# A change to a kernel

A Trainium2 kernel in raw Bass for eight cores. Each change is traced through the code before it is run; then its result is given, and at the end why.

## The inputs

From the reference program:

~~~python
D_MODEL = 1024
BATCH = 4
SEQ = 4096
DEPTH = 1
N_META = 16
CONV_WIDTH = D_MODEL
CONV_KERNEL = 31
POOL_WIDTH = D_MODEL
POOL_WINDOWS = (2, 4, 8, 16)
N_POOL_GROUPS = len(POOL_WINDOWS)
POOL_GROUP_DIM = POOL_WIDTH // N_POOL_GROUPS
N_BRANCHES = 2
D_FF = int(math.ceil(8 * D_MODEL / 3 / 256) * 256)
D_IN = 2 * CONV_WIDTH + POOL_WIDTH + N_BRANCHES * D_MODEL
RMS_EPS = 1e-6
LN_EPS = 1e-5
kernel_name = "hybrid_conv_pool_gated_encoder_block"
def setup_inputs(seed: int = 0) -> dict:
    key = jax.random.key(seed)
    ks = jax.random.split(key, 24)
    f32 = jnp.float32
    L, D = DEPTH, D_MODEL
    def nrm(k, shape, fan_in):
        return jax.random.normal(k, shape, f32) * (fan_in ** -0.5)
    def gain(k, shape):
        return 1.0 + 0.05 * jax.random.normal(k, shape, f32)
    return {
        "x": jax.random.normal(ks[0], (BATCH, SEQ, D), f32),
        "meta_tokens": jax.random.normal(ks[1], (N_META, D), f32),
        "g_mix": gain(ks[2], (L, D)),
        "w_in": nrm(ks[3], (L, D, D_IN), D),
        "b_gate": 0.02 * jax.random.normal(ks[4], (L, N_BRANCHES * D), f32),
        "w_dw": nrm(ks[5], (L, CONV_KERNEL, CONV_WIDTH), CONV_KERNEL),
        "b_dw": 0.02 * jax.random.normal(ks[6], (L, CONV_WIDTH), f32),
        "ln_g": gain(ks[7], (L, CONV_WIDTH)),
        "ln_b": 0.02 * jax.random.normal(ks[8], (L, CONV_WIDTH), f32),
        "w_conv_out": nrm(ks[9], (L, CONV_WIDTH, D), CONV_WIDTH),
        "w_pool": nrm(ks[10], (L, N_POOL_GROUPS, POOL_GROUP_DIM, POOL_GROUP_DIM), POOL_GROUP_DIM),
        "pool_scale": gain(ks[11], (L, POOL_WIDTH)),
        "w_pool_out": nrm(ks[12], (L, POOL_WIDTH, D), POOL_WIDTH),
        "w_o": nrm(ks[13], (L, D, D), D),
        "g_ffn": gain(ks[14], (L, D)),
        "w_ffn_gate": nrm(ks[15], (L, D, D_FF), D),
        "w_ffn_up": nrm(ks[16], (L, D, D_FF), D),
        "w_ffn_down": nrm(ks[17], (L, D_FF, D), D_FF),
        "g_final": gain(ks[18], (D,)),
    }
~~~

## The kernel

This version passes the check below. Parts that the changes do not touch are left out, as marked.

~~~python
import collections
import numpy as np
import concourse.bass as bass
import concourse.mybir as mybir
from concourse.bass_utils import run_bass_kernel_spmd
F32 = mybir.dt.float32
BF16 = mybir.dt.bfloat16
ALU = mybir.AluOpType
AF = mybir.ActivationFunctionType
D = 1024
KC = 8
SEQ = 4096
BATCH = 4
NMETA = 16
DFF = 2816
NFC = DFF // 128
NCORES = 8
TOK = 2048
TT = 512
NB = TOK // TT
HALO = 15
NPC = 5
PW = 416
EXT = NPC * PW
HE = EXT // 2
HP = PW // 2
NG = 16
KW = 31
WINS = (2, 4, 8, 16)
RMS_EPS = 1e-6
LN_EPS = 1e-5
NSLOT = 9
NZT = 21
PIECES = ((0, 256), (256, 256), (512, 256), (768, 416), (1184, 448), (1632, 448))
NX = len(PIECES)
RW = TOK // 2 + 12
RWP = 1040
HALVES = ((0, 1024), (1024, 1024))
S_W = 1040
FD_PARTS = ((0, 0, TT), (1, 0, TT), (2, 0, TT), (3, 0, 256), (3, 256, 256))
(PC_BGA, PC_BGB, PC_PSC, PC_GMIX, PC_GFFN, PC_GFIN) = range(0, 48, 8)
PC_BDW, PC_LNG, PC_LNB = 48, 64, 80
PC_COLS = 96
START = """q00 q01 q03 q02 a00 a01 a02 a03 S0 q11 n00 q10 n01 a10 q12 q13 a11 a12 t00 a13 t02 S1 t01 q23 n10 t03
# ... lines 45 to 48 left out
REACH = {0: (HALO // 2 - 1, PIECES[0][1]), NX - 1: (0, HALO + TOK + 7 - PIECES[-1][0])}
def window_steps(c):
    return max(1, WINS[c // 2].bit_length() - 1 + (WINS[c // 2] > 2))
def rix(g):
    return g % 2 + (4 if g // 2 == KC - 1 else 2 * (g // 2 % 2))
class Plan:
# ... lines 55 to 68 left out
    def put(self, *name):
        self.order.append(name)
    def pump(self, n):
        for _ in range(n):
            if self.bg:
                self.step(self.bg.popleft())
# ... lines 75 to 106 left out
    def load(self, n=1):
        for _ in range(n):
            if self.nld < len(self.weights):
                self.put("ld", self.nld)
                self.nld += 1
    def release(self, *names):
        for n in names:
            self.freed.append(n)
            self.load()
# ... lines 116 to 150 left out
    def windows_done(self, c):
        while ("w", c, 1, window_steps(c) - 1) in self.bg:
            self.step(self.bg.popleft())
    def vg(self, c):
        for p in range(NPC):
            self.put("vg", c, p)
            if p == 2:
                self.put("ao", c, 0)
            self.pump(1)
        self.put("ao", c, 1)
        self.release(f"gate{c}", f"val{c}")
    def conv(self, c):
        self.windows_done(c)
        for g in (2 * c, 2 * c + 1):
            for h in range(2):
                self.put("cv", g, h)
            self.put("acc", g)
            self.pump(1)
            if g + 4 < NG:
                self.put("cw", g + 4)
    def ztile(self, key):
        i, by = self.zfree.popleft()
        self.z[key] = i
        self.zfrom[key] = by
        return i
# ... lines 176 to 188 left out
        self.ztile("po3")
# ... lines 190 to 249 left out
    def gate(self, n, c, b):
        self.ztile((n, c, b))
        self.put(n, c, b)
    def pooled(self, c, b):
        while not self.zfree:
            self.pump(1)
        self.gate("B", c, b)
        self.put("P", c, b)
        self.pump(1)
    def merge(self, c, b):
        self.put("C", c, b)
        for n in "AB":
            self.zfree.append((self.z[n, c, b], ("C", c, b)))
    def fold(self, g):
        for ki in range(2):
            for h in range(2):
                self.put("fold", g, ki, h)
        if g == 1:
            self.zfree.append((self.z["po3"], ("fold", 1, 1, 1)))
            self.release("wpl1", "po2")
        else:
            self.release(f"wpl{g}", f"po{2 * g}", f"po{2 * g + 1}")
        self.pump(2)
    def stage_ffn(self):
# ... lines 274 to 301 left out
                self.put("wfd", j - 2)
        for b in range(3):
            self.put("h2", b)
        for n in range(len(FD_PARTS)):
            for c in range(KC):
                self.put("fd", n, c)
                if c == 1 and n > 0:
                    self.put("sp", n - 1)
                if c == (4 if n == 4 else 3) and n > 0:
                    self.put("on", n - 1)
                    if n == 1:
                        self.put("h2", 3)
        self.put("sp", 4)
        self.put("on", 4)
    def tiles_of(self, name):
        k = name[0]
        if k == "t":
            return [(name, [f"pool{name[2]}"])]
        if k == "vg":
            return [(("gt",) + name[1:], [f"gate{name[1]}"]), (("vl",) + name[1:], [f"val{name[1]}"])]
        if k in "AB":
            return [(name, [f"g{k}{name[1]}"])]
        if k == "C":
            return [(name, [f"co{name[1]}"])]
        if k == "fold":
            g = name[1]
            return [(name, [f"wpl{g}", f"po{2 * g}", f"po{2 * g + 1}"])]
        if k == "lnst":
            return [(("lm", name[1]), []), (("lq", name[1]), [])]
        if k == "wo":
            return [(name, [f"wo{name[2]}"])]
        if k == "gu":
            return [(("fg",) + name[1:], [f"fg{name[1]}"]), (("fu",) + name[1:], [f"fu{name[1]}"])]
        if k in ("S", "cv", "P", "rs", "fd", "sp"):
            return [(name, [])]
        return []
    def count(self):
        self.nth = {}
        kinds = collections.Counter()
        self.tile, self.bank, self.before, self.final = {}, {}, {}, {}
        had = {}
        ring = 0
        for name in self.order:
            kinds[name[0]] += 1
            self.nth[name] = kinds[name[0]]
            for key, weights in self.tiles_of(name):
                self.tile[key] = len(self.tile) + 1
                for w in weights:
                    self.final[w] = self.tile[key]
                if key[0] in ("S", "rs", "sp") or key in (("lm", 0), ("lq", 0)):
                    continue
                self.bank[key] = ring % 6
                self.before[key] = had.get(ring % 6)
                had[ring % 6] = key
                ring += 1
        self.slot, self.loads = {}, {}
        used = collections.Counter()
        where = list(range(NSLOT)) + [None] * len(self.weights)
        for n, w in enumerate(self.weights):
            s = n if n < NSLOT else self.slot[self.freed[n - NSLOT]]
            used[s] += 1
            self.slot[w] = s
            self.loads[w] = 16 * used[s]
class Queue:
    def __init__(self, engine):
        self.engine = engine
        self.passed = {}
    def wait_ge(self, sem, value):
        if value > self.passed.get(id(sem), 0):
            self.passed[id(sem)] = value
            self.engine.wait_ge(sem, value)
def build_nc():
    nc = bass.Bass("TRN2", target_bir_lowering=False)
    plan = Plan()
    nth, tile, z = plan.nth, plan.tile, plan.z
    def din(name, shape, dt=F32):
        return nc.dram_tensor(name, list(shape), dt, kind="ExternalInput")
# ... lines 379 to 389 left out
    ic_d = din("invc", [128, 32])
    cw_d = din("cw", [NG, 128, 512])
    pm_d = din("pmask", [128, 128])
    out_d = nc.dram_tensor("out", [NB, 128, KC * TT], F32, kind="ExternalOutput")
    r_d = nc.dram_tensor("rd", [2 * NB, TT], F32, kind="Internal")
    h1_d = nc.dram_tensor("h1d", [NB, 128, KC * TT], F32, kind="Internal")
    a_d = nc.dram_tensor("ad", [KC, 128, 2, HE], BF16, kind="Internal")
    top = nc.sbuf_top
    cur = [(nc.sbuf_base + 63) // 64 * 64]
    def at(name, shape, dt, off):
        t = nc.alloc_sbuf_tensor_at(name, list(shape), dt, offset=off)
        assert off + int(np.prod(shape[1:])) * mybir.dt.size(dt) <= top, (name, off, top)
        return t
    def reserve(nbytes):
        off = cur[0]
        cur[0] += (nbytes + 63) // 64 * 64
        assert cur[0] <= top, (cur[0], top)
        return off
    def alloc(name, shape, dt):
        return at(name, shape, dt, reserve(int(np.prod(shape[1:])) * mybir.dt.size(dt)))
    pc = alloc("pc_s", [128, PC_COLS], F32)
    ones = alloc("ones_s", [128, 128], F32)
    invc = alloc("invc_s", [128, 32], F32)
# ... lines 413 to 417 left out
    oB = reserve(KC * EXT * 4)
# ... lines 419 to 421 left out
    oZ = reserve(NZT * 2048)
# ... lines 423 to 435 left out
    pmask = at("pmask_s", [128, 128], F32, oW + 8192)
# ... lines 437 to 448 left out
    po3 = at("po3t", [128, 1024], BF16, oZ + z["po3"] * 2048)
    h1b = [at(f"h1b{i}", [128, KC, TT], F32, o) for i, o in enumerate((oM, oM + 16384, oZ + 16384, oW))]
    sq1 = [at(f"sq1_{i}", [128, TT], F32, oZ + i * 2048) for i in range(3)]
    ac1 = [at(f"ac1_{i}", [128, TT], F32, oZ + 6144 + i * 2048) for i in range(2)]
    sgf = [at(f"sgf{i}", [128, TT], F32, oZ + 10240 + i * 2048) for i in range(3)]
    vT = at("vT", [128, KC, TOK], BF16, oA)
    foff = [oM + i * 4096 for i in range(8)] + [oW + i * 4096 for i in range(4)] + \
           [oB + i * 4096 for i in range(10)]
    fT = [at(f"fT{j}", [128, TOK], BF16, foff[j]) for j in range(NFC)]
    FDB = NFC * 128 * 2
    fdoff = [oB + 40960 + i * FDB for i in range(4)] + [oZ + 16384 + i * FDB for i in range(4)]
    rq = [at(f"rq{i}", [128, 128], F32, oZ + 38912 + i * 512) for i in range(2)]
    rb = at("rb", [128, TT], F32, oZ + 38912 + 1024)
    wfd = [at(f"wfd{c}", [128, NFC, 128], BF16, fdoff[c]) for c in range(KC)]
    h2b = [at(f"h2b{i}", [128, KC, TT], F32, o) for i, o in enumerate((oA, oA + 16384, oS))]
    ps = [nc.alloc_psum_tensor(f"ps{i}", [128, 512], F32) for i in range(8)]
    sem = nc.alloc_semaphore
    d_x = [sem(f"d_x{i}") for i in range(NX)]
    d_pc, d_invc, d_pmask, d_po3, d_out = (sem(f"d_{n}") for n in ("pc", "invc", "pmask", "po3", "out"))
    d_slot = [sem(f"d_slot{i}") for i in range(NSLOT)]
    d_cw = [sem(f"d_cw{i}") for i in range(4)]
    d_ad = [sem(f"d_ad{i}") for i in range(4)]
# ... lines 471 to 473 left out
    d_h1 = [sem(f"d_h1{b}") for b in range(NB)]
    d_fd = [sem(f"d_fd{c}") for c in range(KC)]
    d_h2 = [sem(f"d_h2{i}") for i in range(3)]
    d_r = [sem("d_rstore"), sem("d_rload")]
    t_done = sem("t_done")
    a_sqx, a_rstd, a_psb, a_sg, a_conv, a_tanh, a_ln, a_silu, a_weff, a_sqh, a_rsh, a_gate, a_sqo, a_rso, a_take = (
        sem(f"a_{n}") for n in ("sqx", "rstd", "psb", "sg", "conv", "tanh", "ln", "silu", "weff", "sqh", "rsh", "gate",
                                "sqo", "rso", "take"))
    v_const, v_sqx, v_u, v_hb, v_win, v_a, v_acc, v_ln, v_weff, v_pool, v_merge, v_h1, v_v, v_f, v_h2, v_sumo, v_out = (
        sem(f"v_{n}") for n in ("const", "sqx", "u", "hb", "win", "a", "acc", "ln", "weff", "pool", "merge", "h1", "v",
                                "f", "h2", "sumo", "out"))
    g_sub, g_wps, g_sumh = (sem(f"g_{n}") for n in ("sub", "wps", "sumh"))
    e_rms, e_ln = eps[:, 0:1], eps[:, 1:2]
    def pcc(col, c):
        return pc[:, col + c:col + c + 1]
    def par(ap):
        return ap.rearrange("p (e x) -> p e x", e=2)
    def alt(ap):
        return ap.rearrange("p (x e) -> p e x", e=2)
    def w(name, k):
        return (po3 if name == "po3" else slot[plan.slot[name]])[:, k * 128:(k + 1) * 128]
    def wps(g, km):
        return slot[plan.slot[f"wpl{g}"]][:, km * 512:km * 512 + 256]
    def bank(key):
        if key in (("lm", 0), ("lq", 0)):
            return ps[6 if key[0] == "lm" else 7]
        return ps[plan.bank[key]]
    def normed(p, i):
        return 4 * nth["n", p, i // 4] - 3 + i % 4
    def full(p):
        return 4 * max(nth["n", p, 0], nth["n", p, 1])
    def adds_x(p, i):
        return nth["a", p, i] + sum(1 for q in (("q", 0, 2), ("q", 0, 3)) if plan.order.index(q) < plan.order.index(("a", p, i)))
    def squares_x(p, h):
        return nth["q", p, h] - sum(1 for q in (("q", 0, 2), ("q", 0, 3)) if plan.order.index(q) < plan.order.index(("q", p, h)))
    def reach(p):
        lo, hi = REACH.get(p, (0, PIECES[p][1]))
        return lo, hi, hi - lo
    W_AT = {}
# ... lines 513 to 516 left out
    def windows(c):
        return W_AT["w", c, 1, window_steps(c) - 1]
    def ln_at(h, g):
        n = 4
        for t in plan.order:
            if t[0] == "ln":
                n += (2 if t == ("ln", 1, 0) else 0) + (1 if t[2] in far(t[1]) else 2)
                if t == ("ln", h, g):
                    return n
    def far(h):
        return [g for g in range(NG) if (g % 3 if h else g % 2)]
    LN_ALL = max(ln_at(1, g) for g in range(NG))
    def sumh(b, c):
        return 7 * b + c
    def sumo(n, c):
        return 7 * n + c
    def acc_at(g, h, s):
        return 2 * g - 1 + s if g < NG - 2 else 2 * (NG - 3) + 4 * (g - NG + 2) + 2 * h + s + 1
    ACC_ALL = acc_at(NG - 1, 1, 1)
# ... lines 536 to 560 left out
            return v_f, nth[("gu",) + key[1:]]
        if k == "fd":
            return v_h2, nth[key]
    TANH = {}
    for t in plan.order:
        if t[0] in "AB":
            TANH[t] = len(TANH) + 1
    def z_free(key):
        by = plan.zfrom[key]
        if by is None:
            return v_acc, ACC_ALL
        if by[0] == "C":
            return v_merge, 2 * nth[by]
        if by[0] == "ln":
            return v_ln, ln_at(1, NG - 1) if by[1] else ln_at(0, NG - 1)
        if by[0] == "lncopy":
            return v_ln, ln_at(0, NG - 1) + 2
        return t_done, tile[by]
    def u_cols(b):
        x0 = (HALO + b % 2) // 2 + (b // 2) * TT
        return lambda k: uT[:, k, 1 - b % 2, x0:x0 + TT]
    def tensor(e):
        q = Queue(e)
        def empty(key):
            if plan.before[key] is not None:
                s, v = freed(plan.before[key])
                q.wait_ge(s, v)
        def loaded(name):
            if name == "po3":
                q.wait_ge(d_po3, 16)
            else:
                q.wait_ge(d_slot[plan.slot[name]], plan.loads[name])
        def chain(out, pairs):
            for i, (lhsT, rhs) in enumerate(pairs):
                m = e.matmul(out, lhsT=lhsT, rhs=rhs, start=i == 0, stop=i == len(pairs) - 1)
            m.then_inc(t_done, 1)
        def chain_of(out, pair):
            for i in range(KC):
                lhsT, rhs = pair(i)
                m = e.matmul(out, lhsT=lhsT, rhs=rhs, start=i == 0, stop=i == KC - 1)
            m.then_inc(t_done, 1)
        for t in plan.order:
# ... lines 603 to 616 left out
                def pair(i):
                    q.wait_ge(v_u, normed(p, i))
                    return w(f"pool{c}", i), uT[:, i, :, (o + lo) // 2:(o + hi) // 2]
# ... lines 620 to 649 left out
                def pair(i):
                    q.wait_ge(a_weff if c < 4 else v_weff, i + 1)
                    return weff[:, i, c * 128:(c + 1) * 128], mT[:, i, b % 2, (b // 2) * TT:(b // 2 + 1) * TT]
# ... lines 653 to 657 left out
                def pair(i):
                    q.wait_ge(d_rg[b // 2][i], 32)
                    return w(f"co{c}", i), actT[i][b]
# ... lines 661 to 683 left out
                def pair(i):
                    q.wait_ge(v_merge, 2 * nth["C", i, b])
                    return w(f"wo{c}", i), mrg[i][b]
# ... lines 687 to 693 left out
            elif k == "gu":
                _, j, b = t
                tok = slice(b * TT, (b + 1) * TT)
                for key, name in ((("fg", j, b), f"fg{j}"), (("fu", j, b), f"fu{j}")):
                    loaded(name)
                    empty(key)
                    def pair(i):
                        q.wait_ge(v_v, KC * b + i + 1)
                        return w(name, i), vT[:, i, tok]
                    chain_of(bank(key)[:], pair)
            elif k == "fd":
                _, n, c = t
                b, o, m = FD_PARTS[n]
                q.wait_ge(d_fd[c], 16)
                q.wait_ge(v_f, nth["gu", NFC - 1, b])
                empty(t)
                chain(bank(t)[:, 0:m], [(wfd[c][:, j, :], fT[j][:, b * TT + o:b * TT + o + m]) for j in range(NFC)])
            elif k == "sp":
                n = t[1]
                m = FD_PARTS[n][2]
                if n < 4:
                    q.wait_ge(v_sumo, sumo(n, 7))
                    q.wait_ge(a_rso, max(2 * n - 1, 0))
                    for j in range(4):
                        i = e.matmul(ps[6][32 * j:32 * j + 32, 0:m // 4], lhsT=ones[:, 0:32],
                                     rhs=ac1[n % 2][:, j * m // 4:(j + 1) * m // 4], start=True, stop=True,
                                     tile_position=(0, 32 * j))
                    i.then_inc(t_done, 1)
                else:
                    q.wait_ge(a_rso, 2 * n - 1)
                    q.wait_ge(v_sumo, sumo(n, 6))
                    e.matmul(ps[6][:, 0:m], lhsT=ones[:], rhs=ac1[n % 2][:, 0:m], start=True, stop=False)
                    q.wait_ge(a_sqo, KC * len(FD_PARTS))
                    e.matmul(ps[6][:, 0:m], lhsT=ones[:], rhs=sq1[(KC - 1) % 3][:, 0:m], start=False,
                             stop=True).then_inc(t_done, 1)
    def scalar(e):
        q = Queue(e)
        def act(out, in_, func, bias=None, scale=1.0):
            if bias is None:
                return e.activation(out=out, in_=in_, func=func, scale=scale)
            return e.activation(out=out, in_=in_, func=func, scale=scale, bias=bias)
        q.wait_ge(v_const, 3)
        act(warm[:], e_rms, AF.Ln, bias=e_rms)
        for t in plan.order:
            k = t[0]
            if k == "q":
                _, p, h = t
                if p > 0 or h < 2:
                    o, n = PIECES[p]
                    q.wait_ge(d_x[p], 16)
                    act(sqx[:, 2 * h:2 * h + 2, o:o + n], xb[p][:, 2 * h:2 * h + 2, :], AF.Square).then_inc(a_sqx, 1)
            elif k == "S":
                p = t[1]
# ... lines 747 to 813 left out
                        q.wait_ge(t_done, tile["rs", b - 2])
# ... lines 815 to 831 left out
            elif k == "gu":
# ... lines 833 to 835 left out
                if nth[t] > 3:
                    q.wait_ge(v_f, nth[t] - 3)
                act(sgf[(nth[t] - 1) % 3][:], bank(key)[:], AF.Silu).then_inc(a_gate, 1)
            elif k == "fd":
                _, n, c = t
                b, o, m = FD_PARTS[n]
                q.wait_ge(v_h2, nth[t])
                if c == 0:
                    if n > 1:
                        q.wait_ge(t_done, tile["sp", n - 2])
                    out = ac1[n % 2]
                else:
                    if c > 3:
                        q.wait_ge(v_sumo, sumo(n, c - 3))
                    elif n > 0:
                        q.wait_ge(v_sumo, sumo(n - 1, {1: 7, 2: 5, 3: 6}[c]))
                    out = sq1[c % 3]
                act(out[:, 0:m], h2b[b % 3][:, c, o:o + m], AF.Square).then_inc(a_sqo, 1)
            elif k == "sp":
                n = t[1]
                m = FD_PARTS[n][2]
                q.wait_ge(t_done, tile[t])
                if n < 4:
                    if n > 0:
                        q.wait_ge(d_r[0], 16 * n)
                    act(rq[0][:, 0:m // 4], ps[6][:, 0:m // 4], AF.Ln, bias=e_rms).then_inc(a_rso, 1)
                    q.wait_ge(a_rso, 2 * n + 1)
                    act(rq[1][:, 0:m // 4], rq[0][:, 0:m // 4], AF.Exp, scale=-0.5).then_inc(a_rso, 1)
                else:
                    q.wait_ge(v_sumo, sumo(n, 6))
                    act(sq1[0][:, 0:m], ps[6][:, 0:m], AF.Ln, bias=e_rms).then_inc(a_rso, 1)
                    q.wait_ge(a_rso, 2 * n + 1)
                    q.wait_ge(v_out, KC * n)
                    act(ps[7][:, 0:m], sq1[0][:, 0:m], AF.Exp, scale=-0.5).then_inc(a_take, 1)
            elif k == "on":
                n = t[1]
                if n < 4:
                    m = FD_PARTS[n][2]
                    q.wait_ge(d_r[1], 16 * (n + 1))
                    if n > 0:
                        q.wait_ge(v_out, KC * n)
                    act(ps[7][:, 0:m], rb[:, 0:m], AF.Copy).then_inc(a_take, 1)
    def vector(e):
        q = Queue(e)
        def tt(out, a, b, op):
            return e.tensor_tensor(out=out, in0=a, in1=b, op=op)
        def stt(out, a, s, b, op0, op1):
            return e.scalar_tensor_tensor(out=out, in0=a, scalar=s, in1=b, op0=op0, op1=op1)
        e.memset(ones[:], 1.0 / D).then_inc(v_const, 1)
        e.memset(eps[:, 0:1], RMS_EPS).then_inc(v_const, 1)
        e.memset(eps[:, 1:2], LN_EPS).then_inc(v_const, 1)
        done = collections.Counter()
        used = [0, 0]
        def window(c, half, s):
# ... lines 890 to 895 left out
            own = alt(psb[c][:, HALO + t0:HALO + t0 + n])
            q.wait_ge(a_psb, nth["t", NX - 1 if half else 3, c])
            if wd == 2:
                tt(m, alt(psb[c][:, lo:lo + n]), own, ALU.subtract).then_inc(v_win, 1)
                done["win"] += 1
                return
# ... lines 902 to 922 left out
        for t in plan.order:
# ... lines 924 to 1038 left out
            elif k == "vn":
                _, b, c = t
                q.wait_ge(a_rsh, 2 * (b + 1))
                q.wait_ge(v_h1, nth["wo", b, c])
                stt(vT[:, c, b * TT:(b + 1) * TT], h1b[b][:, c, :], pcc(PC_GFFN, c), ps[7][:], ALU.mult,
                    ALU.mult).then_inc(v_v, 1)
            elif k == "gu":
                _, j, b = t
                key = ("fu", j, b)
                q.wait_ge(t_done, tile[key])
                q.wait_ge(a_gate, nth[t])
                if j < 12:
                    q.wait_ge(d_h1[(0, 1, 3)[j // 4]], 16)
                tt(fT[j][:, b * TT:(b + 1) * TT], bank(key)[:], sgf[(nth[t] - 1) % 3][:], ALU.mult).then_inc(v_f, 1)
            elif k == "fd":
                _, n, c = t
                b, o, m = FD_PARTS[n]
                x = h2b[b % 3][:, c, o:o + m]
                q.wait_ge(t_done, tile[t])
                q.wait_ge(d_h2[b % 3], 16 * (b // 3 + 1))
                tt(x, bank(t)[:, 0:m], x, ALU.add).then_inc(v_h2, 1)
                if c > 0 and (n, c) != (4, KC - 1):
                    a = ac1[n % 2][:, 0:m]
                    q.wait_ge(a_sqo, nth[t])
                    q.wait_ge(v_sumo, sumo(n, c - 1))
                    tt(a, a, sq1[c % 3][:, 0:m], ALU.add).then_inc(v_sumo, 1)
            elif k == "on":
                n = t[1]
                b, o, m = FD_PARTS[n]
                q.wait_ge(a_take, n + 1)
                q.wait_ge(v_h2, KC * (n + 1))
                for c in range(KC):
                    x = h2b[b % 3][:, c, o:o + m]
                    stt(x, x, pcc(PC_GFIN, c), ps[7][:, 0:m], ALU.mult, ALU.mult).then_inc(v_out, 1)
    def gpsimd(e):
        q = Queue(e)
        source = {}
        for c in range(KC):
# ... lines 1077 to 1083 left out
        for t in plan.order:
            k = t[0]
            if k == "x":
                p = t[1]
                if p:
                    o, n = PIECES[p]
                    e.dma_start(out=xb[p][:].rearrange("p k t -> p (k t)"),
                                in_=xp_d.ap()[:, KC * o:KC * (o + n)]).then_inc(d_x[p], 16)
            elif k == "ld":
                name = plan.weights[t[1]]
# ... lines 1094 to 1110 left out
                    q.wait_ge(t_done, tile["cv", g - 4, 1])
# ... lines 1112 to 1124 left out
            elif k == "sub":
                _, h, g = t
                d = d_sb[g][:, h * TT:(h + 1) * TT]
                q.wait_ge(v_ln, 1 if h == 0 else 2)
                e.tensor_tensor(out=d, in0=d, in1=zt[z["mean", h]][:], op=ALU.subtract).then_inc(g_sub, 1)
            elif k == "xr":
                b = t[1]
                if b == 0:
                    q.wait_ge(t_done, tile["P", 7, 3])
                    e.dma_start(out=h1b[0][:].rearrange("p k t -> p (k t)"), in_=xr_d.ap()[0]).then_inc(d_xr[0], 16)
            elif k == "wo":
                _, b, c = t
                if c > 0:
                    a = ac1[b % 2][:]
                    q.wait_ge(a_sqh, nth[t])
                    q.wait_ge(g_sumh, sumh(b, c - 1))
                    e.tensor_tensor(out=a, in0=a, in1=sq1[c % 3][:], op=ALU.add).then_inc(g_sumh, 1)
            elif k == "wfd":
                c = t[1]
                q.wait_ge(t_done, tile["wo", NB - 1, KC - 1])
                if c > 3:
                    q.wait_ge(d_h1[2], 16)
                e.dma_start(out=wfd[c][:].rearrange("p j m -> p (j m)"), in_=w_fd.ap()[c]).then_inc(d_fd[c], 16)
    def sync(e):
        q = Queue(e)
        e.dma_start(out=xb[0][:].rearrange("p k t -> p (k t)"), in_=xp_d.ap()[:, 0:KC * PIECES[0][1]]).then_inc(d_x[0], 16)
        e.dma_start(out=pc[:], in_=pc_d.ap()).then_inc(d_pc, 16)
        e.dma_start(out=invc[:], in_=ic_d.ap()).then_inc(d_invc, 16)
        for t in plan.order:
            k = t[0]
            if k == "setup":
                q.wait_ge(v_u, KC * NX)
                e.dma_start(out=pmask[:], in_=pm_d.ap()).then_inc(d_pmask, 16)
            elif k == "im":
                c = t[1]
                for h in range(2):
                    q.wait_ge(d_ad[2 * (c % 2) + h], 16 * (c // 2 + 1))
                if c == 1:
                    q.wait_ge(v_win, max(windows(6), windows(7)))
                elif c == KC - 1:
                    q.wait_ge(v_win, max(W_AT.values()))
                    for h in range(2):
                        q.wait_ge(d_ad[h], 16 * 4)
                for g in (2 * c, 2 * c + 1):
                    if 1 < c < KC - 1:
                        q.wait_ge(t_done, tile["cv", g - 4, 1])
# ... lines 1171 to 1175 left out
            elif k == "si":
                _, h, c = t
                q.wait_ge(a_silu, 2 * nth[t])
                for g in (2 * c, 2 * c + 1):
                    r0 = 64 * (g % 2)
                    e.dma_start(out=cell[c][r0:r0 + 64, :, h, 1, :], in_=actX[g][h]).then_inc(d_rg[h][c], 16)
            elif k == "xr":
# ... lines 1183 to 1185 left out
                if b:
                    q.wait_ge(t_done, tile["P", 7, 3])
                    if b == 2:
                        q.wait_ge(v_merge, 2 * nth["C", 7, 3])
                    e.dma_start(out=h1b[b][:].rearrange("p k t -> p (k t)"), in_=xr_d.ap()[b]).then_inc(d_xr[b], 16)
            elif k == "vn":
                _, b, c = t
                if c == KC - 1:
                    q.wait_ge(v_v, KC * (b + 1))
                    e.dma_start(out=h1_d.ap()[b], in_=h1b[b][:].rearrange("p k t -> p (k t)")).then_inc(d_h1[b], 16)
            elif k == "h2":
                b = t[1]
                q.wait_ge(d_h1[b], 16)
                q.wait_ge(t_done, tile["fu", NFC - 1, 3])
                if b == 3:
                    q.wait_ge(d_out, 16)
                e.dma_start(out=h2b[b % 3][:].rearrange("p k t -> p (k t)"), in_=h1_d.ap()[b]).then_inc(d_h2[b % 3], 16)
            elif k == "sp":
                n = t[1]
                m = FD_PARTS[n][2]
                if n < 4:
                    q.wait_ge(a_rso, 2 * n + 2)
                    e.dma_start(out=r_d.ap()[n:n + 1, 0:m].rearrange("o (j m) -> (o j) m", j=4),
                                in_=rq[1][0::32, 0:m // 4]).then_inc(d_r[0], 16)
                    q.wait_ge(d_r[0], 16 * (n + 1))
                    if n > 0:
                        q.wait_ge(a_take, n)
                    e.dma_start(out=rb[:, 0:m], in_=bass.AP(r_d, n * TT, [[0, 128], [1, m]])).then_inc(d_r[1], 16)
            elif k == "on":
                n = t[1]
                b, o, m = FD_PARTS[n]
                if m == TT:
                    q.wait_ge(v_out, KC * (n + 1))
                    e.dma_start(out=out_d.ap()[b], in_=h2b[b % 3][:].rearrange("p k t -> p (k t)")).then_inc(d_out, 16)
                else:
                    for c in range(0, KC, 2):
                        q.wait_ge(v_out, KC * n + c + 2)
                        e.dma_start(out=out_d.ap()[b].rearrange("p (k t) -> p k t", k=KC)[:, c:c + 2, o:o + m],
                                    in_=h2b[b % 3][:, c:c + 2, o:o + m]).then_inc(d_out, 16)
        q.wait_ge(d_out, 16 * (3 + 2 * 4))
    with nc.Block() as block:
        block.tensor(tensor)
        block.scalar(scalar)
# ... lines 1229 to 1232 left out
def _cols(wm, n):
    k = wm.shape[0] // 128
    return np.ascontiguousarray(wm.reshape(k, 128, n, 128).transpose(2, 1, 0, 3)).reshape(n, 128, k * 128)
def _host_inputs(inputs):
# ... lines 1237 to 1239 left out
    def arr(name):
        return np.asarray(inputs[name], f32)[0]
    def fm(v):
        return np.asarray(v, f32).reshape(KC, 128).T
    pc = np.zeros((128, PC_COLS), f32)
# ... lines 1245 to 1257 left out
    pmask = np.zeros((128, 128), f32)
    pmask[0::2, 0::2] = 1.0 / D
    pmask[1::2, 1::2] = 1.0 / D
    T = SEQ + NMETA
    w_pool = arr("w_pool")
    shared = {
# ... lines 1264 to 1269 left out
        "w_ffn_gate": _cols(arr("w_ffn_gate"), NFC),
        "w_ffn_up": _cols(arr("w_ffn_up"), NFC),
        "w_ffn_down": _cols(arr("w_ffn_down"), 8),
        "pc": pc, "pmask": pmask, "cw": cw.reshape(NG, 128, 512),
    }
    maps = []
    for core in range(NCORES):
# ... lines 1277 to 1283 left out
        invc = np.zeros((128, 32), f32)
# ... lines 1285 to 1300 left out
        maps.append(m)
    return maps
def _gather(results, core):
    o = np.asarray(results[core]["out"]).reshape(2, 2, 128, KC, TT)
    return o.transpose(0, 4, 1, 3, 2).reshape(TOK, D)
_NC_CACHE = {}
def kernel(**inputs):
    maps = _host_inputs(inputs)
    if "nc" not in _NC_CACHE:
        _NC_CACHE["nc"] = build_nc()
    nc = _NC_CACHE["nc"]
    res = run_bass_kernel_spmd(nc, maps, core_ids=list(range(NCORES)))
    out = np.empty((BATCH, SEQ, D), np.float32)
    for core in range(NCORES):
        b, half = core // 2, core % 2
        out[b, half * TOK:(half + 1) * TOK] = _gather(res.results, core)
    return out
~~~

## The check

Each version is built for the chip and then run in the instruction-level simulator with its race detector on. The run must end, and the outputs must be finite and agree with the reference within bounds. A version can fail by a data race, a semaphore race, a deadlock, NaN or inf, wrong values, a read of memory that it has not written, or a refusal by the build. The simulator fills memory that was never written with NaN and refuses most reads of bytes that still belong to an earlier tile.

## Change 1, to the kernel above

~~~diff
--- before.py
+++ after.py
@@ -37,7 +37,12 @@
 RWP = 1040
 HALVES = ((0, 1024), (1024, 1024))
 S_W = 1040
-FD_PARTS = ((0, 0, TT), (1, 0, TT), (2, 0, TT), (3, 0, 256), (3, 256, 256))
+LT = 128
+LO = TT - LT
+FD_PARTS = ((0, 0, TT), (1, 0, TT), (2, 0, TT), (3, 0, LO))
+NP = len(FD_PARTS)
+TMW = 256
+NTM = D // TMW
 (PC_BGA, PC_BGB, PC_PSC, PC_GMIX, PC_GFFN, PC_GFIN) = range(0, 48, 8)
 PC_BDW, PC_LNG, PC_LNB = 48, 64, 80
 PC_COLS = 96
@@ -302,17 +307,24 @@
                 self.put("wfd", j - 2)
         for b in range(3):
             self.put("h2", b)
-        for n in range(len(FD_PARTS)):
+        self.put("lastw",)
+        for n in range(NP):
             for c in range(KC):
                 self.put("fd", n, c)
                 if c == 1 and n > 0:
                     self.put("sp", n - 1)
-                if c == (4 if n == 4 else 3) and n > 0:
+                if c == 3 and n > 0:
                     self.put("on", n - 1)
                     if n == 1:
                         self.put("h2", 3)
-        self.put("sp", 4)
-        self.put("on", 4)
+        for i in range(NTM):
+            self.put("tm", i)
+            if i == 0:
+                self.put("sp", NP - 1)
+            if i < NTM - 1:
+                self.put("pr", i)
+        self.put("pr", NTM - 1)
+        self.put("fin",)
     def tiles_of(self, name):
         k = name[0]
         if k == "t":
@@ -332,7 +344,7 @@
             return [(name, [f"wo{name[2]}"])]
         if k == "gu":
             return [(("fg",) + name[1:], [f"fg{name[1]}"]), (("fu",) + name[1:], [f"fu{name[1]}"])]
-        if k in ("S", "cv", "P", "rs", "fd", "sp"):
+        if k in ("S", "cv", "P", "rs", "fd", "sp", "tm"):
             return [(name, [])]
         return []
     def count(self):
@@ -390,7 +402,10 @@
     ic_d = din("invc", [128, 32])
     cw_d = din("cw", [NG, 128, 512])
     pm_d = din("pmask", [128, 128])
-    out_d = nc.dram_tensor("out", [NB, 128, KC * TT], F32, kind="ExternalOutput")
+    gf_d = din("gfin", [1, D])
+    out_d = nc.dram_tensor("out", [NB - 1, 128, KC * TT], F32, kind="ExternalOutput")
+    oute_d = nc.dram_tensor("out_e", [128, KC * LO], F32, kind="ExternalOutput")
+    outt_d = nc.dram_tensor("out_t", [LT, D], F32, kind="ExternalOutput")
     r_d = nc.dram_tensor("rd", [2 * NB, TT], F32, kind="Internal")
     h1_d = nc.dram_tensor("h1d", [NB, 128, KC * TT], F32, kind="Internal")
     a_d = nc.dram_tensor("ad", [KC, 128, 2, HE], BF16, kind="Internal")
@@ -460,11 +475,19 @@
     rq = [at(f"rq{i}", [128, 128], F32, oZ + 38912 + i * 512) for i in range(2)]
     rb = at("rb", [128, TT], F32, oZ + 38912 + 1024)
     wfd = [at(f"wfd{c}", [128, NFC, 128], BF16, fdoff[c]) for c in range(KC)]
+    wfd4 = [at(f"wfdq{i}", [128, 4, NFC, 128], BF16, fdoff[4 * i]) for i in range(2)]
+    xt = [at("xt0", [LT, 3 * TMW], F32, oB + 63488), at("xt1", [LT, TMW], F32, oZ + 41984)]
+    gt = at("gt", [LT, D], F32, oZ + 10240)
+    tst = at("tst", [LT, NTM, 6], F32, oZ + 14336)
+    tmv = at("tmv", [LT, 2], F32, oZ + 14464)
+    tb = at("tb", [LT, 1], F32, oZ + 14496)
+    tl = at("tl", [LT, 1], F32, oZ + 14528)
+    tr = at("tr", [LT, 1], F32, oZ + 14560)
     h2b = [at(f"h2b{i}", [128, KC, TT], F32, o) for i, o in enumerate((oA, oA + 16384, oS))]
     ps = [nc.alloc_psum_tensor(f"ps{i}", [128, 512], F32) for i in range(8)]
     sem = nc.alloc_semaphore
     d_x = [sem(f"d_x{i}") for i in range(NX)]
-    d_pc, d_invc, d_pmask, d_po3, d_out = (sem(f"d_{n}") for n in ("pc", "invc", "pmask", "po3", "out"))
+    d_pc, d_invc, d_pmask, d_po3, d_out, d_xt, d_gt = (sem(f"d_{n}") for n in ("pc", "invc", "pmask", "po3", "out", "xt", "gt"))
     d_slot = [sem(f"d_slot{i}") for i in range(NSLOT)]
     d_cw = [sem(f"d_cw{i}") for i in range(4)]
     d_ad = [sem(f"d_ad{i}") for i in range(4)]
@@ -476,13 +499,13 @@
     d_h2 = [sem(f"d_h2{i}") for i in range(3)]
     d_r = [sem("d_rstore"), sem("d_rload")]
     t_done = sem("t_done")
-    a_sqx, a_rstd, a_psb, a_sg, a_conv, a_tanh, a_ln, a_silu, a_weff, a_sqh, a_rsh, a_gate, a_sqo, a_rso, a_take = (
+    a_sqx, a_rstd, a_psb, a_sg, a_conv, a_tanh, a_ln, a_silu, a_weff, a_sqh, a_rsh, a_gate, a_sqo, a_rso, a_take, a_tr, a_tm = (
         sem(f"a_{n}") for n in ("sqx", "rstd", "psb", "sg", "conv", "tanh", "ln", "silu", "weff", "sqh", "rsh", "gate",
-                                "sqo", "rso", "take"))
-    v_const, v_sqx, v_u, v_hb, v_win, v_a, v_acc, v_ln, v_weff, v_pool, v_merge, v_h1, v_v, v_f, v_h2, v_sumo, v_out = (
+                                "sqo", "rso", "take", "tr", "tm"))
+    v_const, v_sqx, v_u, v_hb, v_win, v_a, v_acc, v_ln, v_weff, v_pool, v_merge, v_h1, v_v, v_f, v_h2, v_sumo, v_out, v_tm, v_tmo = (
         sem(f"v_{n}") for n in ("const", "sqx", "u", "hb", "win", "a", "acc", "ln", "weff", "pool", "merge", "h1", "v",
-                                "f", "h2", "sumo", "out"))
-    g_sub, g_wps, g_sumh = (sem(f"g_{n}") for n in ("sub", "wps", "sumh"))
+                                "f", "h2", "sumo", "out", "tm", "tmo"))
+    g_sub, g_wps, g_sumh, g_tm = (sem(f"g_{n}") for n in ("sub", "wps", "sumh", "tm"))
     e_rms, e_ln = eps[:, 0:1], eps[:, 1:2]
     def pcc(col, c):
         return pc[:, col + c:col + c + 1]
@@ -528,6 +551,8 @@
     LN_ALL = max(ln_at(1, g) for g in range(NG))
     def sumh(b, c):
         return 7 * b + c
+    def xt_at(i):
+        return xt[0][:, i * TMW:(i + 1) * TMW] if i < 3 else xt[1][:]
     def sumo(n, c):
         return 7 * n + c
     def acc_at(g, h, s):
@@ -561,6 +586,8 @@
             return v_f, nth[("gu",) + key[1:]]
         if k == "fd":
             return v_h2, nth[key]
+        if k == "tm":
+            return v_tm, 2 * key[1] + 1
     TANH = {}
     for t in plan.order:
         if t[0] in "AB":
@@ -711,21 +738,22 @@
             elif k == "sp":
                 n = t[1]
                 m = FD_PARTS[n][2]
-                if n < 4:
-                    q.wait_ge(v_sumo, sumo(n, 7))
-                    q.wait_ge(a_rso, max(2 * n - 1, 0))
+                q.wait_ge(v_sumo, sumo(n, 7))
+                q.wait_ge(a_rso, max(2 * n - 1, 0))
+                if n < NP - 1:
                     for j in range(4):
                         i = e.matmul(ps[6][32 * j:32 * j + 32, 0:m // 4], lhsT=ones[:, 0:32],
                                      rhs=ac1[n % 2][:, j * m // 4:(j + 1) * m // 4], start=True, stop=True,
                                      tile_position=(0, 32 * j))
                     i.then_inc(t_done, 1)
                 else:
-                    q.wait_ge(a_rso, 2 * n - 1)
-                    q.wait_ge(v_sumo, sumo(n, 6))
-                    e.matmul(ps[6][:, 0:m], lhsT=ones[:], rhs=ac1[n % 2][:, 0:m], start=True, stop=False)
-                    q.wait_ge(a_sqo, KC * len(FD_PARTS))
-                    e.matmul(ps[6][:, 0:m], lhsT=ones[:], rhs=sq1[(KC - 1) % 3][:, 0:m], start=False,
-                             stop=True).then_inc(t_done, 1)
+                    chain(ps[6][:, 0:m], [(ones[:], ac1[n % 2][:, 0:m])])
+            elif k == "tm":
+                i = t[1]
+                empty(t)
+                wide = wfd4[i // 2][:, 2 * (i % 2):2 * (i % 2) + 2]
+                chain(bank(t)[:, 0:TMW].rearrange("p (c m) -> p c m", c=2),
+                      [(fT[j][:, 3 * TT + LO:4 * TT], wide[:, :, j, :]) for j in range(NFC)])
     def scalar(e):
         q = Queue(e)
         def act(out, in_, func, bias=None, scale=1.0):
@@ -855,32 +883,45 @@
                 n = t[1]
                 m = FD_PARTS[n][2]
                 q.wait_ge(t_done, tile[t])
-                if n < 4:
+                if n < NP - 1:
                     if n > 0:
                         q.wait_ge(d_r[0], 16 * n)
                     act(rq[0][:, 0:m // 4], ps[6][:, 0:m // 4], AF.Ln, bias=e_rms).then_inc(a_rso, 1)
                     q.wait_ge(a_rso, 2 * n + 1)
                     act(rq[1][:, 0:m // 4], rq[0][:, 0:m // 4], AF.Exp, scale=-0.5).then_inc(a_rso, 1)
                 else:
-                    q.wait_ge(v_sumo, sumo(n, 6))
                     act(sq1[0][:, 0:m], ps[6][:, 0:m], AF.Ln, bias=e_rms).then_inc(a_rso, 1)
                     q.wait_ge(a_rso, 2 * n + 1)
                     q.wait_ge(v_out, KC * n)
                     act(ps[7][:, 0:m], sq1[0][:, 0:m], AF.Exp, scale=-0.5).then_inc(a_take, 1)
             elif k == "on":
                 n = t[1]
-                if n < 4:
-                    m = FD_PARTS[n][2]
-                    q.wait_ge(d_r[1], 16 * (n + 1))
-                    if n > 0:
-                        q.wait_ge(v_out, KC * n)
-                    act(ps[7][:, 0:m], rb[:, 0:m], AF.Copy).then_inc(a_take, 1)
+                m = FD_PARTS[n][2]
+                q.wait_ge(d_r[1], 16 * (n + 1))
+                if n > 0:
+                    q.wait_ge(v_out, KC * n)
+                act(ps[7][:, 0:m], rb[:, 0:m], AF.Copy).then_inc(a_take, 1)
+            elif k == "fin":
+                q.wait_ge(v_tm, 2 * NTM + 2)
+                act(tl[:], tmv[:, 1:2], AF.Ln, bias=tb[:]).then_inc(a_tr, 1)
+                q.wait_ge(a_tr, 1)
+                act(tr[:], tl[:], AF.Exp, scale=-0.5).then_inc(a_tr, 1)
+                q.wait_ge(a_tr, 2)
+                for i in range(2):
+                    q.wait_ge(g_tm, i + 1)
+                    act(xt_at(i), xt_at(i), AF.Copy, scale=tr[:]).then_inc(a_tm, 1)
     def vector(e):
         q = Queue(e)
         def tt(out, a, b, op):
             return e.tensor_tensor(out=out, in0=a, in1=b, op=op)
         def stt(out, a, s, b, op0, op1):
             return e.scalar_tensor_tensor(out=out, in0=a, scalar=s, in1=b, op0=op0, op1=op1)
+        def add_square(n, c):
+            m = FD_PARTS[n][2]
+            a = ac1[n % 2][:, 0:m]
+            q.wait_ge(a_sqo, nth["fd", n, c])
+            q.wait_ge(v_sumo, sumo(n, c - 1))
+            tt(a, a, sq1[c % 3][:, 0:m], ALU.add).then_inc(v_sumo, 1)
         e.memset(ones[:], 1.0 / D).then_inc(v_const, 1)
         e.memset(eps[:, 0:1], RMS_EPS).then_inc(v_const, 1)
         e.memset(eps[:, 1:2], LN_EPS).then_inc(v_const, 1)
@@ -1057,11 +1098,10 @@
                 q.wait_ge(t_done, tile[t])
                 q.wait_ge(d_h2[b % 3], 16 * (b // 3 + 1))
                 tt(x, bank(t)[:, 0:m], x, ALU.add).then_inc(v_h2, 1)
-                if c > 0 and (n, c) != (4, KC - 1):
-                    a = ac1[n % 2][:, 0:m]
-                    q.wait_ge(a_sqo, nth[t])
-                    q.wait_ge(v_sumo, sumo(n, c - 1))
-                    tt(a, a, sq1[c % 3][:, 0:m], ALU.add).then_inc(v_sumo, 1)
+                if c == 0 and n > 0:
+                    add_square(n - 1, KC - 1)
+                elif c > 1:
+                    add_square(n, c - 1)
             elif k == "on":
                 n = t[1]
                 b, o, m = FD_PARTS[n]
@@ -1070,6 +1110,33 @@
                 for c in range(KC):
                     x = h2b[b % 3][:, c, o:o + m]
                     stt(x, x, pcc(PC_GFIN, c), ps[7][:, 0:m], ALU.mult, ALU.mult).then_inc(v_out, 1)
+            elif k == "tm":
+                i = t[1]
+                if i == 0:
+                    add_square(NP - 1, KC - 1)
+                    q.wait_ge(d_xt, 128)
+                q.wait_ge(t_done, tile[t])
+                tt(xt_at(i), bank(t)[:, 0:TMW], xt_at(i), ALU.add).then_inc(v_tm, 1)
+                q.wait_ge(v_tm, 2 * i + 1)
+                e.bn_stats(out=tst[:, i, :], in_=xt_at(i)).then_inc(v_tm, 1)
+                if i == NTM - 1:
+                    q.wait_ge(v_tm, 2 * NTM)
+                    e.bn_aggr(out=tmv[:], in_=tst[:].rearrange("p a b -> p (a b)")).then_inc(v_tm, 1)
+                    q.wait_ge(v_tm, 2 * NTM + 1)
+                    stt(tb[:], tmv[:, 0:1], tmv[:, 0:1], e_rms, ALU.mult, ALU.add).then_inc(v_tm, 1)
+            elif k == "pr":
+                i = t[1]
+                b, o, m = FD_PARTS[NP - 1]
+                q.wait_ge(a_take, NP)
+                q.wait_ge(v_h2, KC * NP)
+                for c in (2 * i, 2 * i + 1):
+                    x = h2b[b % 3][:, c, o:o + m]
+                    stt(x, x, pcc(PC_GFIN, c), ps[7][:, 0:m], ALU.mult, ALU.mult).then_inc(v_out, 1)
+            elif k == "fin":
+                q.wait_ge(d_gt, 16)
+                q.wait_ge(a_tr, 2)
+                for i in range(2, NTM):
+                    stt(xt_at(i), xt_at(i), tr[:], gt[:, i * TMW:(i + 1) * TMW], ALU.mult, ALU.mult).then_inc(v_tmo, 1)
     def gpsimd(e):
         q = Queue(e)
         source = {}
@@ -1145,6 +1212,13 @@
                 if c > 3:
                     q.wait_ge(d_h1[2], 16)
                 e.dma_start(out=wfd[c][:].rearrange("p j m -> p (j m)"), in_=w_fd.ap()[c]).then_inc(d_fd[c], 16)
+            elif k == "tm":
+                i = t[1]
+                if i < 2:
+                    q.wait_ge(d_gt, 16)
+                    q.wait_ge(v_tm, 2 * i + 2)
+                    e.tensor_tensor(out=xt_at(i), in0=xt_at(i), in1=gt[:, i * TMW:(i + 1) * TMW],
+                                    op=ALU.mult).then_inc(g_tm, 1)
     def sync(e):
         q = Queue(e)
         e.dma_start(out=xb[0][:].rearrange("p k t -> p (k t)"), in_=xp_d.ap()[:, 0:KC * PIECES[0][1]]).then_inc(d_x[0], 16)
@@ -1193,6 +1267,16 @@
                 if c == KC - 1:
                     q.wait_ge(v_v, KC * (b + 1))
                     e.dma_start(out=h1_d.ap()[b], in_=h1b[b][:].rearrange("p k t -> p (k t)")).then_inc(d_h1[b], 16)
+                if (b, c) == (NB - 1, KC - 1):
+                    q.wait_ge(d_h1[b], 16)
+                    q.wait_ge(t_done, tile["wo", b, c])
+                    for k8 in range(KC):
+                        x = xt_at(k8 // 2)[:, k8 % 2 * 128:k8 % 2 * 128 + 128]
+                        src = bass.AP(h1_d, (b * 128 * KC + k8) * TT + LO, [[1, LT], [KC * TT, 128]])
+                        e.dma_start(out=x, in_=src, allow_slow_non_contiguous=True).then_inc(d_xt, 16)
+            elif k == "lastw":
+                q.wait_ge(v_f, NFC * NB)
+                e.dma_start(out=gt[:], in_=bass.AP(gf_d, 0, [[0, LT], [1, D]])).then_inc(d_gt, 16)
             elif k == "h2":
                 b = t[1]
                 q.wait_ge(d_h1[b], 16)
@@ -1203,7 +1287,7 @@
             elif k == "sp":
                 n = t[1]
                 m = FD_PARTS[n][2]
-                if n < 4:
+                if n < NP - 1:
                     q.wait_ge(a_rso, 2 * n + 2)
                     e.dma_start(out=r_d.ap()[n:n + 1, 0:m].rearrange("o (j m) -> (o j) m", j=4),
                                 in_=rq[1][0::32, 0:m // 4]).then_inc(d_r[0], 16)
@@ -1214,15 +1298,21 @@
             elif k == "on":
                 n = t[1]
                 b, o, m = FD_PARTS[n]
-                if m == TT:
-                    q.wait_ge(v_out, KC * (n + 1))
-                    e.dma_start(out=out_d.ap()[b], in_=h2b[b % 3][:].rearrange("p k t -> p (k t)")).then_inc(d_out, 16)
-                else:
-                    for c in range(0, KC, 2):
-                        q.wait_ge(v_out, KC * n + c + 2)
-                        e.dma_start(out=out_d.ap()[b].rearrange("p (k t) -> p k t", k=KC)[:, c:c + 2, o:o + m],
-                                    in_=h2b[b % 3][:, c:c + 2, o:o + m]).then_inc(d_out, 16)
-        q.wait_ge(d_out, 16 * (3 + 2 * 4))
+                q.wait_ge(v_out, KC * (n + 1))
+                e.dma_start(out=out_d.ap()[b], in_=h2b[b % 3][:].rearrange("p k t -> p (k t)")).then_inc(d_out, 16)
+            elif k == "pr":
+                c = 2 * t[1]
+                b, o, m = FD_PARTS[NP - 1]
+                q.wait_ge(v_out, KC * (NP - 1) + c + 2)
+                e.dma_start(out=oute_d.ap().rearrange("p (k t) -> p k t", k=KC)[:, c:c + 2, :],
+                            in_=h2b[b % 3][:, c:c + 2, o:o + m]).then_inc(d_out, 16)
+            elif k == "fin":
+                q.wait_ge(a_tm, 2)
+                e.dma_start(out=outt_d.ap()[:, 0:2 * TMW], in_=xt[0][:, 0:2 * TMW]).then_inc(d_out, 16)
+                for i in range(2, NTM):
+                    q.wait_ge(v_tmo, i - 1)
+                    e.dma_start(out=outt_d.ap()[:, i * TMW:(i + 1) * TMW], in_=xt_at(i)).then_inc(d_out, 16)
+        q.wait_ge(d_out, 16 * (NP - 1 + KC // 2 + 1 + NTM - 2))
     with nc.Block() as block:
         block.tensor(tensor)
         block.scalar(scalar)
@@ -1270,6 +1360,7 @@
         "w_ffn_gate": _cols(arr("w_ffn_gate"), NFC),
         "w_ffn_up": _cols(arr("w_ffn_up"), NFC),
         "w_ffn_down": _cols(arr("w_ffn_down"), 8),
+        "gfin": np.asarray(inputs["g_final"], f32).reshape(1, D),
         "pc": pc, "pmask": pmask, "cw": cw.reshape(NG, 128, 512),
     }
     maps = []
@@ -1301,7 +1392,11 @@
         maps.append(m)
     return maps
 def _gather(results, core):
-    o = np.asarray(results[core]["out"]).reshape(2, 2, 128, KC, TT)
+    o = np.empty((NB, 128, KC, TT), np.float32)
+    o[:NB - 1] = np.asarray(results[core]["out"]).reshape(NB - 1, 128, KC, TT)
+    o[NB - 1, :, :, :LO] = np.asarray(results[core]["out_e"]).reshape(128, KC, LO)
+    o[NB - 1, :, :, LO:] = np.asarray(results[core]["out_t"]).reshape(LT, KC, 128).transpose(2, 1, 0)
+    o = o.reshape(2, 2, 128, KC, TT)
     return o.transpose(0, 4, 1, 3, 2).reshape(TOK, D)
 _NC_CACHE = {}
 def kernel(**inputs):
~~~

### Trace

1. The diff, in order.
 - Constants: `FD_PARTS` drops to four parts, the last (3, 0, 384). `NP`=4, `LT`=128, `LO`=384, `TMW`=256 and `NTM`=4 are new.
 - Plan: `lastw`, `tm`, `pr` and `fin` entries; `tm` takes a PSUM ring bank.
 - DRAM: `gfin`, `out_e`, `out_t`; `out` loses a block.
 - SBUF: `wfd4`, `xt`, `gt`, `tst`, `tmv`, `tb`, `tl`, `tr`.
 - Semaphores: `d_xt`, `d_gt`, `a_tr`, `a_tm`, `v_tm`, `v_tmo`, `g_tm`.
 - Tensor: `sp` reworked, `tm` added. Scalar: `sp`/`on` reworked, `fin` added.
 - Vector: `add_square` runs later; `tm`, `pr`, `fin` added. GpSimd: `tm` multiply.
 - Sync: eight transposing loads, `gfin` load, new stores. Host: `gfin`, new gather.

2. Placement. Region B is 8·2080·4 = 66560 bytes. The first four `wfd` end at 40960+4·5632 = 63488, and `xt0` fills 63488 to 66560 exactly. Region Z is 21·2048 = 43008. The second four `wfd` end at 38912, `rq` at 39936, `rb` at 41984, and `xt1` takes 41984 to 43008. `gt` covers 10240 to 14336 and `tst` 14336 to 14432. `tmv`, `tb`, `tl` and `tr` follow at 32-byte or wider gaps up to 14564, all over the old `sgf` (10240 to 16384). No new tile overlaps a live neighbour of the same phase.

3. Can the early `xt` load hit bytes still in use? Sync first waits `v_v` 32, `d_h1[3]` 16 and `t_done` of ("wo",3,7). The `wo` matmuls waited on `v_merge` for every merge, so the gate tiles in Z have been read. `wfd[0]` to `wfd[3]` are loaded over B on that same `wo` value. Some earlier tenants of those tails sit in omitted lines; the printed ones are ordered before.

4. Does the load fetch the right bytes? Its offset is (3·128·8+k8)·512+384 with steps [1,128] and [4096,128]. That is token on partition, feature p along the row, chunk k8. The destination is `xt_at(k8 // 2)` at column (k8%2)·128, so feature k8·128+p lands in model order. The store to `h1_d` was waited for. Each DMA has 16384 four-byte runs, about 1024 per engine, against the 65,535 limit the Trainium skill gives on its DMA page. Eight loads give `d_xt` 128, the only value waited for, so partial completion counts cannot satisfy it.

5. `gt` overwrites `sgf`. Sync waits `v_f` 88, every reader of `sgf`. `tst` is written only after `tm` tiles, and part 3's `fd` waited for ("gu",21,3). `gt` is read after `d_gt` 16 on both GpSimd and Vector. That overlap is ordered.

6. `tm` matmuls. lhsT is `fT[j][:, 1920:2048]`, [128,128]; rhs `wide[:, :, j, :]` is [128,2,128]; the output is 256 fp32, half a bank. `wfd4` covers four contiguous 5632-byte tiles, whose bytes arrive through `wfd[c]`. Tensor has already passed `d_fd[c]` for every c in part 0. `tm` 0 reuses the bank of ("fd",3,2), freed through `v_h2`; four `tm` and two `fd` tiles fill the six-bank ring. Nothing is read unwritten.

7. Does delaying the adds break counts or form a cycle? Run n=0: c=0 and 1 add nothing, c=2 adds square 1, c=7 adds square 6, and ("fd",1,0) adds square 7, making `v_sumo` 7. Each part still gives 7, and `tm` 0 makes 28.
 Scalar at c=4 waits `sumo(n,1)`, produced at Vector's c=2. At c=7 it waits `sumo(n,4)`, produced at c=5. At c=1 of the next part it waits `sumo(n-1,7)`, produced at that part's c=0. The slots are c%3: 7 to 1, 5 to 2, 6 to 3; each reuse has its wait. `ac1` alternates and waits for `sp` n-2. No cycle appears.

8. `sp` 3. Tensor is at `tm` 0, then `sp` 3, waiting `v_sumo` 28 and `a_rso` 5. Vector runs `add_square(3, 7)` before its own `t_done` wait, so 28 comes. `a_rso` 5 is part 2's Ln having read ps[6]. The scalar lost its wait on `sumo(n,6)` before writing `sq1[0]`; does that open a race? Its `t_done` wait on this tile implies `v_sumo` 28, which covers square 6. It writes ps[7] after `v_out` 24, giving `a_take` 4, what `pr` waits for. Bank 7's earlier readers have then finished.

9. `pr` i raises `v_out` to 24+2i+2, exactly sync's value. In-place writes to `h2b[0]` follow `a_take` 4, behind which all squares are read. The block-3 load into `h2b[0]` waits `d_out` 16; only block 0's store has been issued then.

10. Token-major statistics. `v_tm` runs add 2i+1, `bn_stats` 2i+2, `bn_aggr` 9, `tb` 10, each dependent read preceded by a wait. The Trainium skill warns on its VectorE page that same-engine reads need one. `freed` returns 2i+1, past the PSUM read. tb = mean²+eps, and Ln(var+tb) with Exp(-0.5·) yields the RMS factor; `a_tr` 1 and 2 separate the steps.

11. The final product. GpSimd multiplies chunks 0 and 1 by `gt` after `v_tm` 2i+2, past `bn_stats`; its operands are SBUF only. Scalar waits `g_tm`, applies the [128,1] scale with Copy, and `a_tm` 2 releases one 512-column store. Vector does chunks 2 and 3 after `a_tr` 2, and `v_tmo` 1 and 2 release their stores. The per-partition pointer scale is an allowed ACTIVATE operand.

12. Closing count: 3 block stores, 4 `pr`, 1 and 2 in `fin` make 10; the wait is 3+4+1+2. The gather maps `out_t` [token, k, p] to [p, k, token] and `out_e` to columns 0 to 384. Both match the stores.

13. `gfin` joins `shared`; how each map copies it is omitted. Whether the builder takes the element-wise load rests on `allow_slow_non_contiguous=True`, an explicit opt-in.

14. Nothing traced ends in a fault. The riskiest access is the `xt` load over recycled B and Z tails, closed by `q.wait_ge(t_done, tile["wo", b, c])` behind `v_v` and `d_h1`. The forecast is a pass, with residual doubt over omitted tenants and builder acceptance of the new operands.

Verdict before the run: it passes the check (chance of passing: 82 in 100).

### Result

The version read memory that it had not written, or went out of bounds.

~~~text
RuntimeError: Attempt to read data for sbuf tensor wfdq0_199 (id: 162) accessed memory that's potentially conflicting with
  - wfd0_191 (line 415, 
~~~

## Trying a fix

The message says that a read through `wfdq0` touched bytes conflicting with `wfd0`; its list is cut there. 199, 162 and 191 are tensor numbers in it. `wfd4` places `wfdq0` and `wfdq1` by `at` over the bytes of `wfd[0]` to `wfd[7]`, but the GpSimd loads write only through `wfd[c]`. Tensor passes every `d_fd[c]` in part 0, yet `tm` 0 then reads `wide` through `wfdq0`, a tensor that nothing ever wrote. The bytes match; their owner does not. The added `wfd4` line set this off, and `wfdq1` has the same slip for `tm` 2 and 3. A repair can give the loads and both kinds of read one owner. Making each `wfd[c]` a view of `wfd4[c // 4]` supplies that at the same offsets and keeps the two-chunk operand, with no second copy.

~~~diff
--- before.py
+++ after.py
@@ -475,6 +475,6 @@
     rq = [at(f"rq{i}", [128, 128], F32, oZ + 38912 + i * 512) for i in range(2)]
     rb = at("rb", [128, TT], F32, oZ + 38912 + 1024)
-    wfd = [at(f"wfd{c}", [128, NFC, 128], BF16, fdoff[c]) for c in range(KC)]
     wfd4 = [at(f"wfdq{i}", [128, 4, NFC, 128], BF16, fdoff[4 * i]) for i in range(2)]
+    wfd = [wfd4[c // 4][:, c % 4, :, :] for c in range(KC)]
     xt = [at("xt0", [LT, 3 * TMW], F32, oB + 63488), at("xt1", [LT, TMW], F32, oZ + 41984)]
     gt = at("gt", [LT, D], F32, oZ + 10240)
@@ -1212,5 +1212,5 @@
                 if c > 3:
                     q.wait_ge(d_h1[2], 16)
-                e.dma_start(out=wfd[c][:].rearrange("p j m -> p (j m)"), in_=w_fd.ap()[c]).then_inc(d_fd[c], 16)
+                e.dma_start(out=wfd[c].rearrange("p j m -> p (j m)"), in_=w_fd.ap()[c]).then_inc(d_fd[c], 16)
             elif k == "tm":
                 i = t[1]
~~~

Every load, `fd` read and `tm` read now goes through `wfdq0` or `wfdq1`, and all parts are written before use, so the ownership conflict closes. Addresses, semaphore counts and space totals stay as they were. The new risk is small: slicing and rearranging a view, which printed lines already do elsewhere. A larger doubt is a second fault hidden behind the first, in the statistics, the scaled Copy or the recycled `xt` bytes. Chance of passing: 80 in 100.

The patched version passed the check.

The pass confirms that one owner for the loads, the `fd` reads and the `tm` reads satisfies the check, and that the other new parts pass it too. The patched version was not run on a chip. Addresses, waits and instructions stay as they were, so the patch only quiets the check while the program does the same. It adds no order, gives up no part of the change, and mends `wfdq1` along with `wfdq0`.

## Why change 1 failed

The deciding rule is that bytes belong to the tensor they were last written under; it comes from the stated check and the message. Before the change each weight tile was loaded and read through the same `wfd[c]`, which kept these lines within the rule.

On a chip the failing version reads the right bytes after `d_fd[c]`: only the checker objects (not run).

The trace in hindsight. Step 6 went wrong. It saw the alias, "`wfd4` covers four contiguous 5632-byte tiles, whose bytes arrive through `wfd[c]`", and closed with "Nothing is read unwritten". It took equal addresses and a passed semaphore as enough, and did not ask under which tensor the bytes had been written. The check refuses "most reads of bytes that still belong to an earlier tile".

Step 2 has the same gap: "No new tile overlaps a live neighbour of the same phase" follows a list that omits `wfd4`, which overlaps all eight live `wfd` tiles.

Step 10 holds: `tb` is mean·mean+eps, as stated, and its `v_tm` 10 equals the `2 * NTM + 2` that the scalar's `fin` waits for. The other sums recounted (66560, 43008, `d_xt` 128, ten output increments) also hold. Step 14 named the `xt` load as the riskiest access; the fault was the alias of step 6, and the patched version passes with the `xt` load unchanged.

To carry over. When a change adds a second fixed-address tensor over bytes that are written through another tensor, check that every read goes through the tensor the bytes were last written under; matching addresses and waits do not satisfy this checker.
